# A change to a kernel

A Trainium2 kernel in raw Bass. Each change is traced through the code before it is run; then its result is given, and at the end why.

## The inputs

From the reference program:

~~~python
D_MODEL = 1024
BATCH = 1
SEQ = 256
DEPTH = 2
MLA_HEADS = 6
MLA_NOPE = 64
MLA_ROPE = 32
MLA_V = 64
MLA_Q_RANK = 256
MLA_KV_RANK = 128
ATTN_Q_BLOCK = 128
RET_HEADS = 5
RET_DK = 64
RET_DV = 64
RET_CHUNK = 128
MOBA_HEADS = 5
MOBA_DH = 64
MOBA_BLOCK = 256
MOBA_TOPK = 3
MOBA_Q_CHUNK = 64
ROPE_THETA = 10000.0
LN_EPS = 1e-5
RMS_EPS = 1e-6
D_FF = 2816
N_EXPERTS = 8
TOP_K = 2
D_FF_EXPERT = 3584
DN_ALPHA = (2 * DEPTH) ** 0.25
DN_BETA = (8 * DEPTH) ** -0.25
W_MLA_OUT = MLA_HEADS * MLA_V
W_RET_OUT = RET_HEADS * RET_DV
W_MOBA_OUT = MOBA_HEADS * MOBA_DH
MIX_WIDTH = W_MLA_OUT + W_RET_OUT + W_MOBA_OUT
IN_SIZES = (MLA_Q_RANK, MLA_KV_RANK, MLA_ROPE,
            RET_HEADS * RET_DK, RET_HEADS * RET_DK, RET_HEADS * RET_DV, RET_HEADS * RET_DV,
            MOBA_HEADS * MOBA_DH, MOBA_HEADS * MOBA_DH, MOBA_HEADS * MOBA_DH)
D_IN = sum(IN_SIZES)
N_DENSE = (DEPTH + 1) // 2
N_MOE = DEPTH // 2
DEPTH_2 = 1
N_MEM = 256
D_MIX = D_MODEL
D_SGU = D_MIX // 2
def setup_inputs(seed=0):
    out = dict(first_inputs(seed))
    for name, value in second_inputs(seed + 1).items():
        if name != "x":
            out[name + "_2"] = value
    return out
def setup_inputs(seed=0):
    import zlib
    import numpy as np
    out = dict(_drawn_inputs(seed))
    spreads = {}
    factors = {'q_norm_g': 8.0,
     'kv_norm_g': 4.52,
     'beta_mla': 5.297,
     'beta_moba': 7.538,
     'ffn1_norm_2': 6.266,
     'mix_norm_2': 3.067,
     'sgu_ln_g_2': 8.0,
     'sgu_ln_b_2': 8.0,
     'out_norm_a_2': 5.529,
     'out_norm_b_2': 5.196,
     'cross_norm_2': 8.0,
     'mem_norm_2': 8.0,
     'ffn2_norm_2': 8.0,
     'final_norm_2': 2.755}
    for name, (base, spread) in spreads.items():
        noise = np.random.default_rng([zlib.crc32(name.encode()), seed]).standard_normal(out[name].shape)
        drawn = base * np.exp(spread * noise) if base else spread * noise
        out[name] = __import__('jax').numpy.asarray(drawn.astype(out[name].dtype))
    for name, factor in factors.items():
        out[name] = (out[name] * factor).astype(out[name].dtype)
    return out
~~~

## The kernel

This version passes the check below. Parts that the changes do not touch are left out, as marked.

~~~python
from contextlib import ExitStack
from math import lcm
import numpy as np
import concourse.bass as bass
from concourse import mybir
ALU = mybir.AluOpType
ACT = mybir.ActivationFunctionType
F32 = mybir.dt.float32
F32R = mybir.dt.float32r
I32 = mybir.dt.int32
AX = mybir.AxisListType.X
P = 128
T = 2
S = T * P
D = 1024
KD = D // P
CW = 2048
RAW = 6
SPLIT = 3
LEAD = SPLIT - 1
GATING_ROOTS_AT, GATING_SCALE_AT = 3, 5
FU = 256
UNROLL = lcm(RAW, SPLIT, 3) // 3
LB = 3 * UNROLL
DEPTH = 2
ALPHA = (2 * DEPTH) ** 0.25
# ... lines 27 to 33 left out
X_H, X_D = 4, 256
# ... lines 35 to 38 left out
D_FF, D_FFE, NE = 2816, 3584, 8
U_FF = D_FF // FU
# ... lines 41 to 60 left out
STEPS_BY_GROUP = {2: {2: 0, 3: 1, 4: 2}, 3: {1: 3, 2: 4, 3: 5, 4: 6}, 4: {1: 7, 2: 8, 3: 9, 4: 10},
                  5: {1: 11, 2: 12, 3: 13, 4: 14}}
ROTATE_AT = {3: 1, 7: 2}
# ... lines 64 to 69 stand in the diff
CONST_AT, CONST_W = {}, 0
for _name, _w in CONST_PARTS:
    CONST_AT[_name] = (CONST_W, CONST_W + _w)
    CONST_W += _w
COLS = {}
# ... lines 75 to 77 left out
    COLS[_name] = _n
    _n += _w
NCOL = _n
# ... lines 81 to 91 left out
AT, WIDTH = {}, []
for _name, _ws in STREAM:
    AT[_name] = len(WIDTH)
# ... lines 95 to 100 left out
_ffns = [("f0", U_FF), ("f2", U_FF), ("f3", U_FF)]
RAISED = {
# ... lines 103 to 111 stand in the diff
    + [(n, T) for n in ("mix2", "nmem", "ncross", "xo")],
    "mv": [("emb", 1)] + _by_layer(("ln1_", 1), ("ln2_", 1)),
    "pj": _by_layer(("in", 6), ("o", 3)) + [("in2", 5), ("out2", 2), ("wk", 6), ("wv", 2), ("wq", 6), ("xo", 2)],
# ... lines 115 to 120 left out
    RAISED[_k] = [("at0", len(WORK)), ("at1", len(WORK)), ("dil", DIL_H)]
for _k in ("tq", "qk"):
    RAISED[_k] = [("at0", len(UNITS)), ("at1", len(UNITS)), ("dil", DIL_H)]
for _k in ("mx", "p", "tp", "ri"):
    RAISED[_k] = [("at0", sum(SOFT)), ("at1", sum(SOFT)), ("dil", DIL_H)]
# ... lines 126 to 129 left out
    RAISED[_k] = [(n, _c * u) for n, u in _ffns]
# ... lines 131 to 137 left out
class Chunk:
    def __init__(self, base, it=0):
        self.raw = base % RAW
        self.split = base % SPLIT
        self.width = WIDTH[base]
        self.base = base
        self.n = base + LB * it
        self.landed = 16 * (base // RAW + 1) + (16 * (LB // RAW)) * it
def in_chunk(l, c):
    return AT[f"in{l}"] + c if c < 4 else AT[f"inb{l}"] + c - 4
# ... lines 148 to 152 left out
def program(nc, stream, x_in, mem_in, pos_in, consts, route_in, cols_in, rows_in, ws_in, out):
    with ExitStack() as ctx:
# ... lines 155 to 157 left out
        def sem(name):
            if name not in sems:
                sems[name] = ctx.enter_context(nc.semaphore(name))
            return sems[name]
        def at(stage, kind, count):
            if stage == "f1" and kind in UNIT_KINDS:
                return sem(f"f1_{kind}"), count
            return sem(kind), count + before(stage, kind)
        def unit_sem(stage, kind):
            return sem(f"f1_{kind}" if stage == "f1" else kind)
# ... lines 168 to 178 left out
        whi = sb("whi", [P, SPLIT, CW], F32R)
        wlo = sb("wlo", [P, SPLIT, CW], F32R)
        x = sb("resid", [P, T, D])
        r = sb("r", [P, T, D])
        xth = sb("xth", [P, KD, S], F32R)
        xtl = sb("xtl", [P, KD, S], F32R)
# ... lines 185 to 193 left out
        bc = sb("bc", [P, 2, D])
        cst = sb("cst", [P, CONST_W])
        cols = sb("cols", [P, NCOL])
        bn = sb("bn", [P, 2, 6])
        mv = sb("mv", [P, T, 2])
# ... lines 199 to 201 left out
        ss = sb("ss", [P, 4])
        sd = sb("sd", [P, 4])
        rstd = sb("rstd", [P, 4])
        gs = sb("gs", [P, 4, 16])
        eps = sb("eps", [P, 2])
# ... lines 207 to 209 left out
        small = sb("small", [P, 8, 16])
        lg = sb("lg", [P, 8, T, NE])
        posi = sb("posi", [P, T], I32)
        rot = sb("rot", [P, 6, T, 8])
        ps = [ctx.enter_context(nc.psum_tensor(f"ps{b}", [P, 512], F32)) for b in range(8)]
# ... lines 215 to 217 left out
        ident = const("ident")
# ... lines 219 to 227 left out
        earlier, ones, slots, zeros = (route[:, n, :] for n in range(4))
# ... lines 229 to 242 left out
        used = sem("used")
        def f32(ap):
            return ap.bitcast(F32)
# ... lines 246 to 279 left out
            pool.dma_start(ident, consts[:, CONST_AT["ident"][0]:CONST_AT["ident"][1]]).then_inc(sem("ident_in"), 16)
            pool.dma_start(cols[:, :], cols_in).then_inc(sem("cols_in"), 16)
            pool.wait_ge(*at("emb", "x", 1))
            pool.dma_start(cst[:, 0:CONST_AT["ident"][0]], consts[:, 0:CONST_AT["ident"][0]]).then_inc(sem("const_in"), 16)
            pool.dma_start(posi[:, :], pos_in).then_inc(sem("pos_in"), 16)
            chained = [0]
            def link(ins):
                chained[0] += 1
                ins.then_inc(sem("pool_chain"), 1)
                pool.wait_ge(sem("pool_chain"), chained[0])
# ... lines 290 to 323 left out
        def _(pe):
            def mm3(o, ah, al, bh, bl, start, stop):
                pe.matmul(o, ah, bh, start=start, stop=False, skip_group_check=True)
                pe.matmul(o, ah, bl, start=False, stop=False, skip_group_check=True)
                return pe.matmul(o, al, bh, start=False, stop=stop, skip_group_check=True)
            def chunk(c):
                pe.wait_ge(lo_done, c.n + 1)
            def split_done(stage, k):
                pe.wait_ge(*at(stage, "xt", (k // 2 + 1) * dict(RAISED["xt"])[stage] // (KD // 2)))
            def transpose_x(stage, src, kn=KD, banks=(0, 1, 2, 3), ready=None):
                for t in range(T):
                    pe.wait_ge(*(ready(t) if ready else at(stage, "x", t + 1)))
                    for k in range(kn):
                        m = pe.transpose(ps[banks[k // 2]][:, (k % 2) * S + t * P:(k % 2) * S + (t + 1) * P],
# ... lines 338 to 346 stand in the diff
                    for j in range(chunks):
                        c = Chunk(n)
                        n += 1
                        chunk(c)
                        wh = whi[:, c.split, 0:per * width].rearrange("p (k n) -> p k n", k=per)
                        wl = wlo[:, c.split, 0:per * width].rearrange("p (k n) -> p k n", k=per)
                        for t in range(T):
                            if j == 0:
                                free(g, t)
                            for k in range(per):
                                kk = j * per + k
# ... lines 358 to 362 left out
                            if j == chunks - 1 and t < T - 1:
                                m.then_inc(sem("pj"), 1)
                        m.then_inc(used, 1)
            def project_t(name, stage, ready, free):
                for g in range(2):
                    for j in range(2):
                        c = Chunk(AT[name] + 2 * g + j)
                        chunk(c)
                        wh = whi[:, c.split, :].rearrange("p (k n) -> p k n", k=4)
                        wl = wlo[:, c.split, :].rearrange("p (k n) -> p k n", k=4)
                        for q in range(4):
# ... lines 374 to 377 left out
                            for k in range(4):
                                kk = 4 * j + k
                                if g == 0 and q == 0:
                                    split_done(ready, kk)
                                m = mm3(ps[4 * g + q][:, 0:S], wh[:, k, q * P:(q + 1) * P], wl[:, k, q * P:(q + 1) * P],
                                        xth[:, kk, :], xtl[:, kk, :], start=(kk == 0), stop=(kk == 7))
# ... lines 384 to 392 stand in the diff
                        wl = wlo[:, c.split, :].rearrange("p (k n) -> p k n", k=4)
# ... lines 394 to 401 stand in the diff
                def down(c, u, first, last):
                    chunk(c)
                    pe.wait_ge(*at(name, "ht", u + 1))
                    wh = whi[:, c.split, :].rearrange("p (k n) -> p k n", k=2)
                    wl = wlo[:, c.split, :].rearrange("p (k n) -> p k n", k=2)
                    for t in range(T):
                        for n in range(2):
                            for k in range(2):
# ... lines 410 to 416 stand in the diff
                    pe.wait_ge(*at(name, "hu", 2 * u + 2))
                    for t in range(T):
                        for k in range(2):
                            m = pe.transpose(ps[2][:, k * S + t * P:k * S + (t + 1) * P], hs[:, t, k * P:(k + 1) * P], ident)
                    m.then_inc(unit_sem(name, "ut"), 1)
                def unit(u, base, it, first):
# ... lines 423 to 429 stand in the diff
                with pe.Fori(0, loops) as it:
                    for j in range(UNROLL):
# ... lines 432 to 435 left out
            def experts():
                first_chunk = AT["f1"]
# ... lines 438 to 443 left out
                def gate_up(q, a, b):
                    for j, c in enumerate((a, b)):
                        chunk(c)
                        wh = whi[:, c.split, :].rearrange("p (k n) -> p k n", k=4)
                        wl = wlo[:, c.split, :].rearrange("p (k n) -> p k n", k=4)
                        for k in range(4):
                            kk = 4 * j + k
                            m = mm3(ps[0][:, :], xth[:, kk, q * P:(q + 1) * P], xtl[:, kk, q * P:(q + 1) * P],
                                    wh[:, k, :], wl[:, k, :], start=(kk == 0), stop=(kk == 7))
                        m.then_inc(used, 1)
# ... lines 454 to 577 left out
            def mixer(l, xt_stage):
# ... lines 579 to 587 left out
                def in_part(g, j, t):
                    c = Chunk(in_chunk(l, 2 * g + j))
                    width = IN_WIDTHS[g]
                    if t == 0:
                        chunk(c)
                    if j == 0:
                        free_in(g, t)
                    wh = whi[:, c.split, 0:4 * width].rearrange("p (k n) -> p k n", k=4)
# ... lines 596 to 603 stand in the diff
                    if t == 0 and j == 1:
                        m.then_inc(sem("pj"), 1)
                    if t == 1:
                        m.then_inc(used, 1)
                def latent(stage, width, ks, bank, free):
                    c = Chunk(AT[stage])
                    chunk(c)
                    kn = ks[1] - ks[0]
                    wh = whi[:, c.split, 0:c.width].rearrange("p (k n) -> p k n", k=kn)
                    wl = wlo[:, c.split, 0:c.width].rearrange("p (k n) -> p k n", k=kn)
# ... lines 614 to 622 left out
                    m.then_inc(used, 1)
# ... lines 624 to 703 left out
                def turn_mix(part):
# ... lines 705 to 712 left out
                    m.then_inc(sem("tr"), 1)
                def o_part(c, t, n, ks, col, width):
                    wh = whi[:, c.split, 0:width * len(ks)].rearrange("p (k n) -> p k n", k=len(ks))
                    wl = wlo[:, c.split, 0:width * len(ks)].rearrange("p (k n) -> p k n", k=len(ks))
                    for j, kk in enumerate(ks):
                        pe.wait_ge(*at(f"mix{l}", "xt", next(b for a, b, _ in MIX_TURNS if kk < b)))
# ... lines 719 to 721 left out
                def o_latent(n, t):
# ... lines 723 to 727 left out
                    if (n, t) == (1, 1):
                        pe.wait_ge(*at(hd, "qk", len(UNITS)))
# ... lines 730 to 737 stand in the diff
                in_part(1, 1, 1)
                pe.wait_ge(*at(f"lat{l}", "xt", 1))
                latent(f"uq{l}", 288, (0, 2), lambda t, part: UQ_BANKS[2 * t + part], free_uq)
                pe.wait_ge(*at(f"lat{l}", "xt", 2))
# ... lines 742 to 764 left out
                m.then_inc(used, 1)
                for part in (3, 4):
                    turn_mix(part)
                for t in range(T):
# ... lines 769 to 771 left out
                    if t == T - 1:
                        m.then_inc(used, 1)
                    chunk(d)
                    for n in range(2):
# ... lines 776 to 818 stand in the diff
                if g == 4:
                    pe.wait_ge(*at("in2", f"ev{t}", (5, 1)[t]))
# ... lines 821 to 849 left out
            for i in range(X_H + 2):
# ... lines 851 to 869 left out
                if 1 <= i < X_H + 1:
                    n = i - 1
                    pe.wait_ge(sem("x_p"), n + 1)
                    for b in range(4):
                        m = pe.transpose(ps[4 + n % 2][:, b * P:(b + 1) * P], prob[:, n % 2, b * P:(b + 1) * P], ident)
                    m.then_inc(sem("x_tp"), 1)
# ... lines 876 to 883 stand in the diff
            chained = [0]
            def link(ins):
                chained[0] += 1
                ins.then_inc(sem("act_chain"), 1)
                act.wait_ge(sem("act_chain"), chained[0])
            def hi(c):
                act.wait_ge(landed[c.raw], c.landed)
                if not (isinstance(c.n, int) and c.n < SPLIT):
                    act.wait_ge(used, c.n - SPLIT + 1)
                act.activation(whi[:, c.split, 0:c.width], raw[:, c.raw, 0:c.width], ACT.Copy).then_inc(hi_done, 1)
            def advance(upto):
                while cursor[0] <= min(upto, NCHUNK - 1):
                    hi(Chunk(cursor[0]))
                    cursor[0] += 1
            def split_x(stage, gain=None, kn=KD, dst=xth, banks=(0, 1, 2, 3)):
                for b in range((kn + 1) // 2):
                    act.wait_ge(*at(stage, "tr", b + 1))
                    ks = range(2 * b, min(2 * b + 2, kn))
                    if gain is None:
                        act.activation(dst[:, 2 * b:2 * b + 2, :], ps[banks[b]][:, :].rearrange("p (k s) -> p k s", k=2),
                                       ACT.Copy).then_inc(sem("xh"), 1)
                        continue
# ... lines 906 to 919 stand in the diff
                        act.wait_ge(*tile_ready(t))
                    link(act.activation(junk[:, t, :], src[:, t, :], ACT.Square, accum_out=ss[:, t:t + 1]))
                    act.activation(sd[:, t:t + 1], ss[:, t:t + 1], ACT.Sqrt, bias=eps[:, 1:2], scale=1.0 / D).then_inc(
                        sem("sd"), 1)
            def evac(stage, g, t, dst, width, bank, func=ACT.Copy, scale=1.0):
                act.wait_ge(*group_done(stage, g, t))
                act.activation(dst, ps[bank][:, 0:width], func, scale=scale).then_inc(sem("ev0"), 1)
# ... lines 927 to 931 left out
            def ffn(name, units, scaled=None):
                first_chunk = AT[name]
                def unit(u, base, it, chunks):
# ... lines 935 to 939 left out
                    for t in range(T):
                        act.activation(sg[:, t, :], ps[t][:, 0:FU], ACT.Silu,
                                       scale=rstd[:, t:t + 1] if scaled else 1.0).then_inc(unit_sem(name, "sg"), 1)
# ... lines 943 to 1034 left out
                            sem("sd"), 1)
            def mixer(l):
# ... lines 1037 to 1051 left out
                                       scale=cols[:, COLS[f"mix{l}"] + k:COLS[f"mix{l}"] + k + 1]).then_inc(sem("xh"), 1)
# ... lines 1053 to 1086 left out
                for t in range(T):
                    for part in range(2):
                        if (t, part) == (1, 1):
                            act.wait_ge(used, AT[f"uq{l}"] + 1)
                        else:
                            act.wait_ge(sem("uq_done"), 3 * l + 2 * t + part + 1)
                        act.activation(qc[:, t, 3 * part:3 * part + 3, :],
                                       ps[UQ_BANKS[2 * t + part]][:, 0:288].rearrange("p (h d) -> p h d", h=3),
                                       ACT.Copy).then_inc(sem("ev"), 1)
# ... lines 1096 to 1103 left out
                squares(f"moba{l}", [(r[:, t, O_MOBA:D], h[:, t, C_PAIR:C_PAIR + 320], ss[:, 2 + t:3 + t]) for t in range(T)])
                advance(AT[f"o{l}"] + 4)
# ... lines 1106 to 1120 stand in the diff
                    for t in range(T):
                        act.activation(lg[:, 1, t, :], lg[:, 0, t, :], ACT.Exp, bias=small[:, 0, t:t + 1]).then_inc(
# ... lines 1123 to 1125 left out
                else:
# ... lines 1127 to 1129 left out
                    with act.If(overfull == 0):
                        experts()
# ... lines 1132 to 1149 stand in the diff
                if g == 0:
                    act.wait_ge(*at("nmix", "rs", 1))
# ... lines 1152 to 1155 left out
            last = AT["in2"] + 9
            act.wait_ge(sem("sgu_var"), 1)
            act.activation(gs[:, 2, :], gs[:, 1, :], ACT.Sqrt, bias=eps[:, 0:1], scale=1.0 / HD).then_inc(sem("sd"), 1)
            act.wait_ge(sem("ws_tr"), 1)
            for b in range(2):
                act.activation(wst[:, 4 * b:4 * b + 4, :], ps[4 + b][:, :].rearrange("p (g j) -> p g j", g=4),
                               ACT.Copy).then_inc(sem("ws_t"), 1)
# ... lines 1163 to 1167 left out
            act.activation(sd[:, 2:4], ss[:, 2:4], ACT.Sqrt, bias=eps[:, 1:2], scale=1.0 / 512).then_inc(sem("sd"), 1)
# ... lines 1169 to 1179 left out
            for g in range(2):
                advance(AT["wv"] + 2 * g + 1 + LEAD)
                if g == 1:
                    act.wait_ge(used, AT["wv"] + 4)
                    split_x("ncross", COLS["cross"], banks=(4, 5, 6, 7))
                evac("wv", g, 0, xv[:, 0, 512 * g:512 * g + 512], 512, 2 * g)
            for j in range(KD):
                advance(AT["wq"] + 2 * (j // 4) + 1 + LEAD)
                act.wait_ge(*tile_done("wq", j))
                act.activation(qt[:, j, :], ps[j][:, 0:S], ACT.Copy).then_inc(sem("ev"), 1)
            last = AT["wq"] + 3
            for i in range(X_H):
# ... lines 1192 to 1194 left out
                for t in range(T):
                    m = act.activation(prob[:, i % 2, t * S:(t + 1) * S], ps[2 + i % 2][:, t * S:(t + 1) * S], ACT.Exp,
                                       bias=nmax[:, i, t:t + 1], scale=X_D ** -0.5, accum_out=rsum[:, i, t:t + 1])
                m.then_inc(sem("x_p"), 1)
# ... lines 1199 to 1205 stand in the diff
        @block.vector
        def _(dve):
            cursor = [0]
            chained = [0]
            def link(ins):
                chained[0] += 1
                ins.then_inc(sem("dve_chain"), 1)
                dve.wait_ge(sem("dve_chain"), chained[0])
            def lo(c):
                dve.wait_ge(hi_done, c.n + 1)
                dve.tensor_tensor(wlo[:, c.split, 0:c.width], raw[:, c.raw, 0:c.width], f32(whi[:, c.split, 0:c.width]),
                                  ALU.subtract).then_inc(lo_done, 1)
            def advance(upto):
                while cursor[0] <= min(upto, NCHUNK - 1):
                    lo(Chunk(cursor[0]))
                    cursor[0] += 1
            def split_x(stage, gain=None, kn=KD, dsth=xth, dstl=xtl, banks=(0, 1, 2, 3)):
                for b in range((kn + 1) // 2):
                    if gain is None:
                        dve.wait_ge(*at(stage, "xh", b + 1))
                        dve.tensor_tensor(dstl[:, 2 * b:2 * b + 2, :], ps[banks[b]][:, :].rearrange("p (k s) -> p k s", k=2),
                                          f32(dsth[:, 2 * b:2 * b + 2, :]), ALU.subtract).then_inc(sem("xt"), 1)
                        continue
                    n = min(2 * b + 2, kn)
                    dve.wait_ge(*at(stage, "xh", n))
                    for k in range(2 * b, n):
                        m = dve.scalar_tensor_tensor(out=dstl[:, k, :], in0=ps[banks[b]][:, (k % 2) * S:(k % 2 + 1) * S],
                                                     scalar=cols[:, gain + k:gain + k + 1], in1=f32(dsth[:, k, :]),
# ... lines 1234 to 1260 stand in the diff
                    p = ps[4 + 2 * t + n][:, :]
                    if b == 1.0:
                        m = dve.scalar_tensor_tensor(out=dst[:, t, cut], in0=x[:, t, cut], scalar=float(a), in1=p,
                                                     op0=ALU.mult, op1=ALU.add)
                    else:
                        m = dve.scalar_tensor_tensor(out=dst[:, t, cut], in0=p, scalar=float(b), in1=x[:, t, cut],
                                                     op0=ALU.mult, op1=ALU.add)
                    m.then_inc(sem("resid"), 1)
                dve.wait_ge(*at(stage, "resid", 2 * t + 2))
            def residual(stage, done, b, first_tile=None):
                if first_tile:
                    dve.wait_ge(*first_tile)
                    sums(stage, x, 1.0, b, 0)
                dve.wait_ge(*done)
                for t in range(1 if first_tile else 0, T):
                    sums(stage, x, 1.0, b, t)
# ... lines 1277 to 1434 left out
            def mixer(l):
# ... lines 1436 to 1495 left out
                                                 in1=f32(xth[:, k, :]), op0=ALU.mult, op1=ALU.subtract).then_inc(sem("xt"), 1)
# ... lines 1497 to 1558 left out
                dve.wait_ge(used, AT[f"ukv{l}"] + 1)
# ... lines 1560 to 1573 left out
                    if i == 17:
                        split_mix(2)
                scale(f"moba{l}", 2, O_MOBA, D)
# ... lines 1577 to 1597 stand in the diff
                        mine = lg[:, 0, t].unsqueeze(2).to_broadcast([P, NE, NE])
                        other = lg[:, 0, t].unsqueeze(1).to_broadcast([P, NE, NE])
                        dve.tensor_tensor(lg3[:, 0, t], other, mine, ALU.is_gt)
# ... lines 1601 to 1607 left out
                    dve.tensor_scalar(lg[:, 3], lg[:, 2], 2.0, None, ALU.is_lt).then_inc(sem("rt_sel"), 1)
# ... lines 1609 to 1613 left out
                    for t in range(T):
                        link(dve.tensor_scalar(lg[:, 5, t], lg[:, 4, t], small[:, 2, t:t + 1], None, ALU.mult))
# ... lines 1616 to 1625 stand in the diff
                    n = cursor[0]
                    with dve.If(overfull == 0):
                        experts()
                        dve.wait_ge(sem("e_sc"), NE)
                    with dve.Else():
                        cursor[0] = n
                        ffn("f1", U_MOE, gated=True)
# ... lines 1633 to 1643 stand in the diff
            link(dve.tensor_copy(small[:, 3, 0:T], posi[:, :]))
            for t in range(T):
# ... lines 1646 to 1653 left out
            link(dve.scalar_tensor_tensor(out=red, in0=turns, scalar=-p1, in1=ang, op0=ALU.mult, op1=ALU.add))
            link(dve.scalar_tensor_tensor(out=red, in0=turns, scalar=-p2, in1=red, op0=ALU.mult, op1=ALU.add))
# ... lines 1656 to 1663 stand in the diff
            link(dve.tensor_scalar(cosr, rot[:, 5], -2.0, 1.0, ALU.mult, ALU.add))
            for g in range(5):
                advance(AT["in2"] + 2 * g + 1 + LEAD)
                if g >= 2:
                    if g == 2:
                        dve.wait_ge(*at("nmix", "rs", 1))
# ... lines 1670 to 1736 left out
            for i in range(X_H + 2):
# ... lines 1738 to 1757 left out
                        if n == X_H - 1:
                            m.then_inc(sem("x"), 1)
# ... lines 1760 to 1767 stand in the diff
            for t in range(T):
                dve.wait_ge(*at("fin", "sd", t + 1))
# ... lines 1770 to 1819 left out
    def ffn(name, gate, up, down):
        units = gate.shape[0] * gate.shape[2] // FU
        per = units // gate.shape[0]
        first_chunk = AT[name]
        for u in range(units):
            e, c = u // per, (u % per) * FU
            gu = np.concatenate([gate[e, :, c:c + FU].reshape(KD, P, FU), up[e, :, c:c + FU].reshape(KD, P, FU)], axis=2)
            v = gu.transpose(1, 0, 2)
            first = first_chunk + max(3 * u - 1, 0)
            big[first] = v[:, 0:4].reshape(P, CW)
            big[first + 1] = v[:, 4:8].reshape(P, CW)
            last = first_chunk + (3 * u + 4 if u < units - 1 else 3 * u + 2)
            big[last] = down[e, c:c + FU].reshape(2, P, D).transpose(1, 0, 2).reshape(P, CW)
# ... lines 1833 to 1900 left out
~~~

## The check

Each version is built for the chip and then run in the instruction-level simulator with its race detector on. The run must end, and the outputs must be finite and agree with the reference within bounds. A version can fail by a data race, a semaphore race, a deadlock, NaN or inf, wrong values, a read of memory that it has not written, or a refusal by the build. The simulator fills memory that was never written with NaN and refuses most reads of bytes that still belong to an earlier tile.

## Change 1, to the kernel above

~~~diff
--- before.py
+++ after.py
@@ -64,6 +64,7 @@
 MLA_SQUARES_AT, SUMS_AT, GATES_AT, NORM_AT = 11, 12, 15, 16
 MIX_TURNS = ((0, 2, 4), (2, 3, 5), (3, 5, 0), (5, 7, 1), (7, 8, 2))
 B_TQ, B_S, B_TP, B_O = 7, 0, 1, 2
+X_TURNS = ((2, 3), (6, 7))
 CONST_PARTS = [("ret", RET_H * S), ("moba", MOBA_H * 384), ("mla", 384), ("dil", 384), ("cos_a", T * 16),
                ("sin_a", T * 16), ("cos_b", T * 32), ("sin_b", T * 32), ("inv_freq", 8),
                ("tril", P), ("tri8", 64), ("ident", P)]
@@ -103,9 +104,9 @@
     "tr": [("emb", 4)] + _by_layer(("lat", 2), ("mix", 5), ("ln1_", 4), ("ln2_", 4), skip=("ln2_1",))
     + [(n, 4) for n in ("n1", "nmix", "mix2", "nmem", "ncross", "xo", "n2")],
     "xh": [("emb", 4)] + _by_layer(("lat", 3), ("mix", KD), ("ln1_", 4), ("ln2_", 4), skip=("ln2_1",))
-    + [(n, 4 if n == "xo" else KD) for n in ("n1", "nmix", "mix2", "nmem", "ncross", "xo", "n2")],
+    + [(n, {"xo": 4, "n1": T * KD, "nmix": T * KD, "n2": T * KD}.get(n, KD)) for n in ("n1", "nmix", "mix2", "nmem", "ncross", "xo", "n2")],
     "xt": [("emb", 4)] + _by_layer(("lat", 2), ("mix", KD), ("ln1_", 4), ("ln2_", 4), skip=("ln2_1",))
-    + [(n, 4 if n == "xo" else KD) for n in ("n1", "nmix", "mix2", "nmem", "ncross", "xo", "n2")],
+    + [(n, {"xo": 4, "n1": T * KD, "nmix": T * KD, "n2": T * KD}.get(n, KD)) for n in ("n1", "nmix", "mix2", "nmem", "ncross", "xo", "n2")],
     "sd": [("emb", T)] + _by_layer(("ln1_", T), ("ln2_", T))
     + [(n, 1 if n in ("sgu", "mixa", "mix2") else T) for n in ("sgu", "mixa", "mix2", "nmem", "ncross", "fin")],
     "x": [("emb", T)] + _by_layer(("lat", T), ("mix", 5), ("ln1_", T), ("ln2_", T))
@@ -338,9 +339,39 @@
                                          src[:, t, k * P:(k + 1) * P], ident)
                         if t == T - 1 and (k % 2 == 1 or k == kn - 1):
                             m.then_inc(sem("tr"), 1)
+            def turn_tile(stage, t, ready=None):
+                pe.wait_ge(*(ready(t) if ready else at(stage, "x", t + 1)))
+                for k in range(KD):
+                    m = pe.transpose(ps[X_TURNS[t][k // 4]][:, (k % 4) * P:(k % 4 + 1) * P], x[:, t, k * P:(k + 1) * P], ident)
+                    if k % 4 == 3:
+                        m.then_inc(sem("tr"), 1)
+            def tile_split(stage, t, k):
+                per = dict(RAISED["xt"])[stage] // T
+                pe.wait_ge(*at(stage, "xt", t * per + (k + 1 if per == KD else k // 4 + 1)))
             def project(name, stage, ah, al, groups, kn, bank, ready, free, turned_in_course=None):
                 n = AT[name]
+                if name == "in2":
+                    for t in range(T):
+                        turn_tile(ready, t, lambda t: at("f2", "resid", 2 * t + 2))
+                        for j in range(2):
+                            c = Chunk(n + j)
+                            if t == 0:
+                                chunk(c)
+                            wh = whi[:, c.split, :].rearrange("p (k n) -> p k n", k=4)
+                            wl = wlo[:, c.split, :].rearrange("p (k n) -> p k n", k=4)
+                            for k in range(4):
+                                kk = 4 * j + k
+                                tile_split(ready, t, kk)
+                                m = mm3(ps[bank(0, t)][:, :], ah[:, kk, t * P:(t + 1) * P], al[:, kk, t * P:(t + 1) * P],
+                                        wh[:, k, :], wl[:, k, :], start=(kk == 0), stop=(kk == kn - 1))
+                            if t == T - 1:
+                                m.then_inc(used, 1)
+                        if t == 0:
+                            m.then_inc(sem("pj"), 1)
+                    n += 2
                 for g, (width, chunks) in enumerate(groups):
+                    if g == 0 and name == "in2":
+                        continue
                     if g == 1 and turned_in_course:
                         transpose_x(*turned_in_course)
                     per = kn // chunks
@@ -384,9 +415,24 @@
                             if j == 1 and q < 3:
                                 m.then_inc(sem("pj"), 1)
                         m.then_inc(used, 1)
-            def ffn(name, units, ready=None):
+            def ffn(name, units, stage=None, ready=None):
                 first_chunk = AT[name]
-                def gate_up(a, b, ready=None):
+                def first_gate_up(a, b):
+                    for t in range(T):
+                        turn_tile(stage, t, ready)
+                        for j, c in enumerate((a, b)):
+                            if t == 0:
+                                chunk(c)
+                            wh = whi[:, c.split, :].rearrange("p (k n) -> p k n", k=4)
+                            wl = wlo[:, c.split, :].rearrange("p (k n) -> p k n", k=4)
+                            for k in range(4):
+                                kk = 4 * j + k
+                                tile_split(stage, t, kk)
+                                m = mm3(ps[t][:, :], xth[:, kk, t * P:(t + 1) * P], xtl[:, kk, t * P:(t + 1) * P],
+                                        wh[:, k, :], wl[:, k, :], start=(kk == 0), stop=(kk == 7))
+                            if t == T - 1:
+                                m.then_inc(used, 1)
+                def gate_up(a, b):
                     for j, c in enumerate((a, b)):
                         chunk(c)
                         wh = whi[:, c.split, :].rearrange("p (k n) -> p k n", k=4)
@@ -394,8 +440,6 @@
                         for t in range(T):
                             for k in range(4):
                                 kk = 4 * j + k
-                                if ready and t == 0:
-                                    split_done(ready, kk)
                                 m = mm3(ps[t][:, :], xth[:, kk, t * P:(t + 1) * P], xtl[:, kk, t * P:(t + 1) * P],
                                         wh[:, k, :], wl[:, k, :], start=(kk == 0), stop=(kk == 7))
                         m.then_inc(used, 1)
@@ -410,7 +454,7 @@
                                 m = mm3(ps[4 + 2 * t + n][:, :], hth[:, k, t * P:(t + 1) * P], htl[:, k, t * P:(t + 1) * P],
                                         wh[:, k, n * 512:(n + 1) * 512], wl[:, k, n * 512:(n + 1) * 512],
                                         start=first and k == 0, stop=last and k == 1)
-                        if last and t == 0 and name in ("f2", "f3"):
+                        if last and t == 0 and name != "f1":
                             m.then_inc(sem(f"first_tile_{name}"), 1)
                     m.then_inc(used, 1)
                 def turn(u):
@@ -423,7 +467,7 @@
                     gate_up(Chunk(base, it), Chunk(base + 1, it))
                     down(Chunk(base + 2, it), u - 1, first, False)
                     turn(u)
-                gate_up(Chunk(first_chunk), Chunk(first_chunk + 1), ready)
+                (first_gate_up if stage else gate_up)(Chunk(first_chunk), Chunk(first_chunk + 1))
                 turn(0)
                 unit(1, first_chunk + 2, 0, True)
                 loops = (units - 3) // UNROLL
@@ -596,8 +640,8 @@
                     wl = wlo[:, c.split, 0:4 * width].rearrange("p (k n) -> p k n", k=4)
                     for k in range(4):
                         kk = 4 * j + k
-                        if g == 0 and t == 0:
-                            split_done(xt_stage, kk)
+                        if g == 0:
+                            tile_split(xt_stage, t, kk)
                         m = mm3(ps[in_bank(g, t)][:, 0:width], xth[:, kk, t * P:(t + 1) * P],
                                 xtl[:, kk, t * P:(t + 1) * P], wh[:, k, :], wl[:, k, :], start=(kk == 0),
                                 stop=(kk == KD - 1))
@@ -730,8 +774,10 @@
                     m = o_part(c, t, n, range(0, 3), 0, 512)
                     if t == 1:
                         m.then_inc(used, 1)
-                for j, t in ((0, 0), (0, 1), (1, 0), (1, 1)):
-                    in_part(0, j, t)
+                for t in range(T):
+                    turn_tile(xt_stage, t)
+                    for j in range(2):
+                        in_part(0, j, t)
                 for j, t in ((0, 0), (0, 1), (1, 0)):
                     in_part(1, j, t)
                 transpose_x(f"lat{l}", h, kn=3, banks=(0, 1))
@@ -776,43 +822,39 @@
                         m = o_part(d, t, n, range(7, 8), 512 * n, 1024)
                         m.then_inc(used if (t, n) == (1, 1) else sem("pj"), 1)
             pe.wait_ge(sem("ident_in"), 16)
-            transpose_x("emb", x)
             xt_stage = "emb"
             for l in range(DEPTH):
                 mixer(l, xt_stage)
-                transpose_x(f"ln1_{l}", x)
                 if l == 1:
                     c = Chunk(AT["router"])
                     chunk(c)
-                    split_done("ln1_1", KD - 1)
-                    for t in range(T):
+                    for t in range(T):
+                        turn_tile("ln1_1", t)
                         for k in range(KD):
-                            m = mm3(ps[3][:, t * NE:(t + 1) * NE], xth[:, k, t * P:(t + 1) * P],
+                            tile_split("ln1_1", t, k)
+                            m = mm3(ps[4][:, t * NE:(t + 1) * NE], xth[:, k, t * P:(t + 1) * P],
                                     xtl[:, k, t * P:(t + 1) * P], whi[:, c.split, k * NE:(k + 1) * NE],
                                     wlo[:, c.split, k * NE:(k + 1) * NE], start=(k == 0), stop=(k == KD - 1))
                     m.then_inc(used, 1)
                 if l == 0:
                     ffn("f0", U_FF, "ln1_0")
-                    transpose_x("ln2_0", x)
                     xt_stage = "ln2_0"
                     continue
                 pe.wait_ge(sem("rt_sel"), 1)
                 pe.wait_ge(sem("route_in"), 16)
                 sel = lg[:, 3]
-                pe.matmul(ps[3][:, 32:40], earlier, sel[:, 0], start=True, stop=True)
-                pe.matmul(ps[3][:, 40:48], earlier, sel[:, 1], start=True, stop=False)
-                pe.matmul(ps[3][:, 40:48], ones, sel[:, 0], start=False, stop=True)
-                pe.matmul(ps[3][:, 48:56], ones, sel[:, 0], start=True, stop=False)
-                pe.matmul(ps[3][:, 48:56], ones, sel[:, 1], start=False, stop=True).then_inc(sem("rt_rank"), 1)
+                pe.matmul(ps[4][:, 32:40], earlier, sel[:, 0], start=True, stop=True)
+                pe.matmul(ps[4][:, 40:48], earlier, sel[:, 1], start=True, stop=False)
+                pe.matmul(ps[4][:, 40:48], ones, sel[:, 0], start=False, stop=True)
+                pe.matmul(ps[4][:, 48:56], ones, sel[:, 0], start=True, stop=False)
+                pe.matmul(ps[4][:, 48:56], ones, sel[:, 1], start=False, stop=True).then_inc(sem("rt_rank"), 1)
                 pe.wait_ge(sem("rt_flag"), 1)
                 overfull = pe.value_load(flag[0:1, 0:1], min_val=0, max_val=1)
                 with pe.If(overfull == 0):
                     experts()
                 with pe.Else():
                     ffn("f1", U_MOE)
-            transpose_x("n1", x, ready=lambda t: at("ln2_1", "x", t + 1))
-            ffn("f2", U_FF, "n1")
-            transpose_x("nmix", x, ready=lambda t: at("f2", "resid", 2 * t + 2))
+            ffn("f2", U_FF, "n1", lambda t: at("ln2_1", "x", t + 1))
             def free_in2(g, t):
                 if g in (2, 3):
                     pe.wait_ge(*at("in2", "ev0", 2 * g - 3 + t))
@@ -876,8 +918,7 @@
             transpose_x("xo", bc)
             project("xo", "xo", xth, xtl, [(512, 2)] * 2, KD, lambda g, t: 4 + 2 * t + g, "xo",
                     lambda g, t: None)
-            transpose_x("n2", x, ready=lambda t: at("xo", "resid", 2 * t + 2))
-            ffn("f3", U_FF, "n2")
+            ffn("f3", U_FF, "n2", lambda t: at("xo", "resid", 2 * t + 2))
         @block.scalar
         def _(act):
             cursor = [0]
@@ -906,14 +947,30 @@
                     for k in ks:
                         act.activation(dst[:, k, :], ps[banks[b]][:, (k % 2) * S:(k % 2 + 1) * S], ACT.Copy,
                                        scale=cols[:, gain + k:gain + k + 1]).then_inc(sem("xh"), 1)
-            def ln_roots(stage, ready):
+            def split_tile(stage, t, gain=None):
+                for k in range(KD):
+                    src = ps[X_TURNS[t][k // 4]]
+                    if k % 4 == 0:
+                        act.wait_ge(*at(stage, "tr", 2 * t + k // 4 + 1))
+                        if gain is None:
+                            act.activation(xth[:, k:k + 4, t * P:(t + 1) * P], src[:, :].rearrange("p (k s) -> p k s", k=4),
+                                           ACT.Copy).then_inc(sem("xh"), 1)
+                    if gain is not None:
+                        act.activation(xth[:, k, t * P:(t + 1) * P], src[:, (k % 4) * P:(k % 4 + 1) * P], ACT.Copy,
+                                       scale=cols[:, gain + k:gain + k + 1]).then_inc(sem("xh"), 1)
+            def layer_norm(stage, ready, upto=0, split=None):
+                split = split or (stage, None)
+                act.activation(sd[:, 3:4], eps[:, 0:1], ACT.Sqrt)
+                act.wait_ge(*at(stage, "mv", 1))
+                act.activation(sd[:, 0:1], mv[:, 0, 1:2], ACT.Sqrt, bias=eps[:, 0:1]).then_inc(sem("sd"), 1)
+                advance(upto)
+                split_tile(split[0], 0, split[1])
                 act.wait_ge(*ready)
                 link(act.activation(x[:, 1, :], r[:, 1, :], ACT.Copy, accum_out=ss[:, 0:1]))
                 link(act.activation(ss[:, 1:2], ss[:, 0:1], ACT.Copy, scale=-1.0 / D))
-                act.wait_ge(*at(stage, "mv", 1))
-                act.activation(sd[:, 0:1], mv[:, 0, 1:2], ACT.Sqrt, bias=eps[:, 0:1]).then_inc(sem("sd"), 1)
                 link(act.activation(x[:, 1, :], r[:, 1, :], ACT.Square, bias=ss[:, 1:2], accum_out=ss[:, 2:3]))
                 act.activation(sd[:, 1:2], ss[:, 2:3], ACT.Sqrt, bias=eps[:, 0:1], scale=1.0 / D).then_inc(sem("sd"), 1)
+                split_tile(split[0], 1, split[1])
             def rms_roots(stage, tile_ready, junk, src):
                 for t in range(T):
                     if tile_ready:
@@ -1106,15 +1163,12 @@
                 split_mix(3)
                 split_mix(4)
             act.wait_ge(sem("eps_set"), 2)
-            ln_roots("emb", (sem("x_in1"), 16))
-            advance(LEAD - 1)
-            split_x("emb")
+            layer_norm("emb", (sem("x_in1"), 16), LEAD - 1)
             act.wait_ge(sem("cols_in"), 16)
             for l in range(DEPTH):
                 mixer(l)
-                advance(AT[f"o{l}"] + 4 + LEAD)
-                ln_roots(f"ln1_{l}", at(f"o{l}", "resid", 4))
-                split_x(f"ln1_{l}")
+                advance(AT[f"o{l}"] + 5)
+                layer_norm(f"ln1_{l}", at(f"o{l}", "resid", 4), AT[f"o{l}"] + 6)
                 if l == 1:
                     advance(AT["router"] + LEAD)
                     act.wait_ge(sem("rt_max"), 1)
@@ -1132,18 +1186,20 @@
                     with act.Else():
                         cursor[0] = n
                         ffn("f1", U_MOE)
-                ln_roots(f"ln2_{l}", at(f"f{l}", "resid", 4))
                 if l == 0:
-                    split_x(f"ln2_{l}")
+                    advance(in_chunk(1, 1))
+                    layer_norm("ln2_0", at("f0", "resid", 4))
+                else:
+                    layer_norm("ln2_1", at("f1", "resid", 4), 0, ("n1", COLS["ffn1"]))
             def rms_of_x(stage, before):
                 rms_roots(stage, lambda t: at(before, "resid", 2 * t + 2), r, x)
-            split_x("n1", COLS["ffn1"])
             squares_of_x("n1", lambda t: at("ln2_1", "x", t + 1))
             ffn("f2", U_FF, "n1")
             act.wait_ge(sem("angle"), 1)
             act.activation(rot[:, 4], rot[:, 2], ACT.Sin).then_inc(sem("sines"), 1)
             act.activation(rot[:, 5], rot[:, 2], ACT.Sin, scale=0.5).then_inc(sem("sines"), 1)
-            split_x("nmix", COLS["in2"])
+            for t in range(T):
+                split_tile("nmix", t, COLS["in2"])
             squares_of_x("nmix", lambda t: at("f2", "resid", 2 * t + 2))
             for g in range(5):
                 advance(AT["in2"] + 2 * g + 1 + LEAD)
@@ -1199,7 +1255,8 @@
                 advance(last + 1 + i if i < SPLIT else 0)
             split_x("xo")
             advance(AT["xo"] + 3 + LEAD)
-            split_x("n2", COLS["ffn2"])
+            for t in range(T):
+                split_tile("n2", t, COLS["ffn2"])
             squares_of_x("n2", lambda t: at("xo", "resid", 2 * t + 2))
             ffn("f3", U_FF, "n2")
             rms_of_x("fin", "f3")
@@ -1234,27 +1291,44 @@
                                                      op0=ALU.mult, op1=ALU.subtract)
                         if kn == KD or k % 2 == 1 or k == kn - 1:
                             m.then_inc(sem("xt"), 1)
-            def layer_norm(stage, row, tile):
-                for t in range(T):
-                    tile(t)
+            def split_tile(stage, t, gain=None):
+                per = dict(RAISED["xh"])[stage] // T
+                for k in range(KD):
+                    src, cut = ps[X_TURNS[t][k // 4]], slice(t * P, (t + 1) * P)
+                    if gain is None:
+                        if k % 4 == 0:
+                            dve.wait_ge(*at(stage, "xh", t * per + k // 4 + 1))
+                            dve.tensor_tensor(xtl[:, k:k + 4, cut], src[:, :].rearrange("p (k s) -> p k s", k=4),
+                                              f32(xth[:, k:k + 4, cut]), ALU.subtract).then_inc(sem("xt"), 1)
+                        continue
+                    if k % 4 == 0:
+                        dve.wait_ge(*at(stage, "xh", t * per + k + 4))
+                    dve.scalar_tensor_tensor(out=xtl[:, k, cut], in0=src[:, (k % 4) * P:(k % 4 + 1) * P],
+                                             scalar=cols[:, gain + k:gain + k + 1], in1=f32(xth[:, k, cut]),
+                                             op0=ALU.mult, op1=ALU.subtract).then_inc(sem("xt"), 1)
+            def layer_norm(stage, row, tile, upto=0, split=None):
+                split = split or (stage, None)
+                def normed_tile(t, mean, sign):
+                    link(dve.scalar_tensor_tensor(out=r[:, t, :], in0=r[:, t, :], scalar=mean, in1=bc[:, 0, :],
+                                                  op0=sign, op1=ALU.mult))
+                    dve.wait_ge(*at(stage, "sd", t + 1))
+                    link(dve.reciprocal(rstd[:, t:t + 1], sd[:, t:t + 1]))
+                    dve.scalar_tensor_tensor(out=x[:, t, :], in0=r[:, t, :], scalar=rstd[:, t:t + 1], in1=bc[:, 1, :],
+                                             op0=ALU.mult, op1=ALU.add).then_inc(sem("x"), 1)
+                tile(0)
                 for a in range(2):
                     m = dve.bn_stats(bn[:, a, :], r[:, 0, 512 * a:512 * a + 512])
                 link(m)
                 dve.bn_aggr(mv[:, 0, :], bn[:, :, :].rearrange("p a s -> p (a s)")).then_inc(sem("mv"), 1)
                 dve.wait_ge(*at(stage, "mv", 1))
                 dve.wait_ge(sem(f"rows{row}"), 16)
-                for t in range(T):
-                    if t == 0:
-                        mean, sign = mv[:, 0, 0:1], ALU.subtract
-                    else:
-                        mean, sign = ss[:, 1:2], ALU.add
-                        dve.wait_ge(*at(stage, "sd", T))
-                    link(dve.scalar_tensor_tensor(out=r[:, t, :], in0=r[:, t, :], scalar=mean, in1=bc[:, 0, :],
-                                                  op0=sign, op1=ALU.mult))
-                    dve.wait_ge(*at(stage, "sd", t + 1))
-                    link(dve.reciprocal(rstd[:, t:t + 1], sd[:, t:t + 1]))
-                    dve.scalar_tensor_tensor(out=x[:, t, :], in0=r[:, t, :], scalar=rstd[:, t:t + 1], in1=bc[:, 1, :],
-                                             op0=ALU.mult, op1=ALU.add).then_inc(sem("x"), 1)
+                normed_tile(0, mv[:, 0, 0:1], ALU.subtract)
+                tile(1)
+                split_tile(split[0], 0, split[1])
+                advance(upto)
+                dve.wait_ge(*at(stage, "sd", T))
+                normed_tile(1, ss[:, 1:2], ALU.add)
+                split_tile(split[0], 1, split[1])
             def sums(stage, dst, a, b, t):
                 for n in range(2):
                     cut = slice(512 * n, 512 * n + 512)
@@ -1577,21 +1651,20 @@
                 advance(AT[f"o{l}"] + 4)
                 split_mix(3)
                 split_mix(4)
-            layer_norm("emb", 0, lambda t: dve.wait_ge(sem(f"x_in{t}"), 16))
-            split_x("emb")
-            advance(LEAD - 1)
+            layer_norm("emb", 0, lambda t: dve.wait_ge(sem(f"x_in{t}"), 16), LEAD - 1)
             dve.wait_ge(sem("cols_in"), 16)
             dve.wait_ge(sem("const_in"), 16)
             for l in range(DEPTH):
                 mixer(l)
-                advance(AT[f"o{l}"] + 4 + LEAD)
-                dve.wait_ge(used, AT[f"o{l}"] + 5)
-                layer_norm(f"ln1_{l}", 2 + 4 * l, lambda t: sums(f"o{l}", r, ALPHA, 1.0, t))
-                split_x(f"ln1_{l}")
+                advance(AT[f"o{l}"] + 5)
+                def output_sums(t):
+                    dve.wait_ge(*(at(f"o{l}", "pj", 2) if t == 0 else (used, AT[f"o{l}"] + 5)))
+                    sums(f"o{l}", r, ALPHA, 1.0, t)
+                layer_norm(f"ln1_{l}", 2 + 4 * l, output_sums, AT[f"o{l}"] + 6)
                 if l == 1:
                     advance(AT["router"] + LEAD)
                     dve.wait_ge(used, AT["router"] + 1)
-                    link(dve.tensor_copy(lg[:, 0], ps[3][:, 0:T * NE].rearrange("p (t e) -> p t e", t=T)))
+                    link(dve.tensor_copy(lg[:, 0], ps[4][:, 0:T * NE].rearrange("p (t e) -> p t e", t=T)))
                     dve.tensor_reduce(small[:, 0, 0:T], lg[:, 0], AX, ALU.max, negate=True).then_inc(sem("rt_max"), 1)
                     tri8 = const("tri8").rearrange("p (e f) -> p e f", e=NE)
                     for t in range(T):
@@ -1616,10 +1689,10 @@
                         link(dve.tensor_copy(gexp[:, :, t].rearrange("p (e n) -> p e n", e=NE),
                                              lg[:, 5, t].unsqueeze(2).to_broadcast([P, NE, U_MOE // 2 // NE])))
                     dve.wait_ge(sem("rt_rank"), 1)
-                    link(dve.scalar_tensor_tensor(out=lg[:, 6], in0=ps[3][:, 32:48].rearrange("p (t e) -> p t e", t=T), scalar=1.0,
+                    link(dve.scalar_tensor_tensor(out=lg[:, 6], in0=ps[4][:, 32:48].rearrange("p (t e) -> p t e", t=T), scalar=1.0,
                                                   in1=lg[:, 3], op0=ALU.add, op1=ALU.mult))
                     link(dve.tensor_scalar(lg[:, 6], lg[:, 6], -1.0, None, ALU.add))
-                    link(dve.tensor_reduce(small[:, 4, 0:1], ps[3][:, 48:56], AX, ALU.max))
+                    link(dve.tensor_reduce(small[:, 4, 0:1], ps[4][:, 48:56], AX, ALU.max))
                     link(dve.tensor_scalar(flag[:, :], small[:, 4, 0:1], float(P), None, ALU.is_gt))
                     dve.sem_inc(sem("rt_flag"), 1)
                     overfull = dve.value_load(flag[0:1, 0:1], min_val=0, max_val=1)
@@ -1633,11 +1706,12 @@
                         dve.wait_ge(used, AT["f1"] + 3 * U_MOE)
                 else:
                     ffn("f0", U_FF)
-                    dve.wait_ge(used, AT["f0"] + 3 * U_FF)
-                layer_norm(f"ln2_{l}", 4 + 4 * l, lambda t: sums(f"f{l}", r, ALPHA, 1.0, t))
-                if l == 0:
-                    split_x(f"ln2_{l}")
-            split_x("n1", COLS["ffn1"])
+                    advance(in_chunk(1, 1))
+                def ffn_sums(t):
+                    if l == 0:
+                        dve.wait_ge(*((sem("first_tile_f0"), 1) if t == 0 else (used, AT["f0"] + 3 * U_FF)))
+                    sums(f"f{l}", r, ALPHA, 1.0, t)
+                layer_norm(f"ln2_{l}", 4 + 4 * l, ffn_sums, 0, ("n1", COLS["ffn1"]) if l else None)
             ffn("f2", U_FF, scaled="n1")
             ang, turns, red = rot[:, 0], rot[:, 1], rot[:, 2]
             dve.wait_ge(sem("pos_in"), 16)
@@ -1656,8 +1730,12 @@
             link(dve.scalar_tensor_tensor(out=red, in0=turns, scalar=-p3, in1=red, op0=ALU.mult, op1=ALU.add))
             lim = 3.1415925
             dve.tensor_scalar(red, red, lim, -lim, ALU.min, ALU.max).then_inc(sem("angle"), 1)
-            residual("f2", (used, AT["f2"] + 3 * U_FF), 0.5, (sem("first_tile_f2"), 1))
-            split_x("nmix", COLS["in2"])
+            dve.wait_ge(sem("first_tile_f2"), 1)
+            sums("f2", x, 1.0, 0.5, 0)
+            dve.wait_ge(used, AT["f2"] + 3 * U_FF)
+            sums("f2", x, 1.0, 0.5, 1)
+            for t in range(T):
+                split_tile("nmix", t, COLS["in2"])
             dve.wait_ge(sem("sines"), 2)
             cosr, sinr = rot[:, 3], rot[:, 4]
             link(dve.tensor_tensor(rot[:, 5], rot[:, 5], rot[:, 5], ALU.mult))
@@ -1760,8 +1838,12 @@
                 advance(last + 1 + i if i < SPLIT else 0)
             split_x("xo")
             advance(AT["xo"] + 3 + LEAD)
-            residual("xo", (used, AT["xo"] + 4), 1.0)
-            split_x("n2", COLS["ffn2"])
+            dve.wait_ge(*at("xo", "pj", 2))
+            sums("xo", x, 1.0, 1.0, 0)
+            dve.wait_ge(used, AT["xo"] + 4)
+            sums("xo", x, 1.0, 1.0, 1)
+            for t in range(T):
+                split_tile("n2", t, COLS["ffn2"])
             ffn("f3", U_FF, scaled="n2")
             residual("f3", (used, AT["f3"] + 3 * U_FF), 0.5, (sem("first_tile_f3"), 1))
             dve.wait_ge(sem("rows11"), 16)
~~~

### Trace

1. Hunks, in order.
- `X_TURNS`: tile 0 in banks 2, 3 and tile 1 in banks 6, 7.
- `RAISED`: `xh`/`xt` of n1, nmix, n2 become 16; `tr` stays 4.
- PE: `turn_tile`, `tile_split`; `project` runs group 0 of in2 tile by tile; `first_gate_up`; `first_tile_f0` added; `in_part` waits per tile and its g=0 order changes; router and rank matmuls move from `ps[3]` to `ps[4]`; seven `transpose_x` calls go.
- Act: `split_tile`; `ln_roots` becomes `layer_norm` with a dummy Sqrt into `sd[:, 3:4]` and moved `advance` calls.
- DVE: `split_tile`; `layer_norm` interleaves the tiles; `output_sums`, `ffn_sums` and the xo sums start tile 0 early, the f2 sums are written out in the order they had; reads move to `ps[4]`.

2. Counts. `turn_tile` raises `tr` at k=3 and k=7, so 2 per tile and 4 per stage. Without gain Act raises `xh` at k=0 and k=4: 2 per tile, total 4. With gain it raises 8 per tile, total 16. DVE does the same for `xt`. `tile_split` has `per` = 2 or 8. For ln1_0, t=1, k=5 it waits for 2+1+1 = 4; for n1, t=1, k=7 for 8+8 = 16. DVE's gain wait at t=1, k=4 is 8+4+4 = 16, so Act has left bank 7 before DVE enters it. These agree with `RAISED`.

3. Are banks 6 and 7 free for tile 1? At ln1 and ln2, `sums` reads `ps[4 + 2 * t + n]`, so tile 1 reads 6, 7 and ends with `dve.wait_ge(*at(stage, "resid", 2 * t + 2))`. `normed_tile(1, ...)` follows, and `turn_tile` waits for x 2. At nmix and n2 it waits for resid 4. The FFN's first down into 6, 7 follows the t=1 `tile_split` waits.

4. Banks 2 and 3: the FFN's later `turn(0)` writes `ps[2]` only after all tile-0 `xt` waits. The last mix turn uses bank 2, and `o_part` waited for its split. `first_gate_up` accumulates in `ps[0]` and `ps[1]`, apart from all four turn banks.

5. Does in2's or the mixer's first group collide with banks 6, 7? `in_bank` and in2's bank lambda are left out. `free_in2` has g=2 wait for `ev0` 1+t and g=3 for 3+t, which suits a rotation 4, 5, 6, 7 with group 0 in 4, 5, though it does not prove it. The printed lines show no collision.

6. Early sums. `m.then_inc(used if (t, n) == (1, 1) else sem("pj"), 1)` raises `pj` at (0,0), (0,1), (1,0). So `at(f"o{l}", "pj", 2)` means both halves of tile 0 are done. In xo, bank is `4 + 2 * t + g` and `pj` is raised once per group at t=0; the value 2 covers banks 4 and 5. `first_tile_f0` is raised once, in the one call with `last`, and f1 is excluded. While DVE reads 4, 5, PE writes 6, 7: other banks, so the bank-collision rule of the Trainium skill's PSUM page is kept.

7. Can Act overwrite `xth` while o or gate matmuls still read it? The Trainium skill's TensorE page states that matmuls complete in program order. `tr` is raised by a transpose issued behind those readers, and Act waits for `tr`. DVE waits for `xh` before `xtl`. The writes for t=1 hit other columns than the t=0 matmuls read.

8. Layer-norm waits. DVE: sums 0, mv, normed 0 (needs sd 1), sums 1, split 0, advance, sd 2, normed 1, split 1. Act: mv, sd 1, advance, split 0, resid 4 (or x_in1), three linked steps, sd 2, split 1. PE: turn 0 after x 1, matmuls, turn 1 after x 2. Act's split 0 needs turn 0, which needs only x 1. Resid 4 is raised before DVE's split 0. No cycle here. Act's scratch write to `x[:, 1, :]` comes after resid 4, hence after sums 1 read it, and the DVE writes r tile 1 after sd 2.

9. Dummy `sd[:, 3:4]`: the only reader of column 3 is the mix2 reciprocal, behind all the layer norms. The next meaningful write to column 3 is Act's own, many chain waits later. `eps` is set by `act.wait_ge(sem("eps_set"), 2)`.

10. New demand: tile 0's matmuls need both first chunks split before `turn_tile(1)`, and `used` rises only at t=1. SPLIT is 3, so both chunks fit. Emb: `LEAD - 1` = 1, chunks 0 and 1. ln1_0: advance to AT[o]+5 before and +6 inside; `hi(AT+6)` waits for `used` AT+4, raised by the o matmuls. DVE does `lo(AT+6)` after split 0, which itself needs only turn 0. Layer 1: router is at AT+5, as the same pattern shows. ln2_0: `advance(in_chunk(1, 1))` on both engines; the second hi waits for all but the last f0 chunk. n2: `advance(AT["xo"] + 3 + LEAD)` reaches f3's second chunk.

11. The same question for n1 and nmix: could PE wait for chunk in2+1 while Act sits in `split_tile("nmix", 1)`, which needs `turn_tile(1)` behind those matmuls? Nothing printed between `ffn("f2", ...)` and the split advances, and `layer_norm("ln2_1", ..., 0, ...)` advances nothing. It hinges on the hidden ends of Act's and DVE's `ffn` and `experts`. The cap `min(upto, NCHUNK - 1)` makes sense only if an advance runs past the stream's end, and f3 is the last user; the printed `+ LEAD` calls fit that. With a lead of 2 past the last chunk, in2+1 and f2+1 are split in time. The explicit call for f0 leaves a doubt, but no printed line shows a cycle.

12. Reordered `in_part(0, ...)`: (j0,t0), (j1,t0), (j0,t1), (j1,t1). `pj` rises at (1,0), `used` at t=1 for j=0 then j=1, in stream order. In2 likewise raises one `pj` and two `used`; `n += 2` precedes the skip.

13. Router in `ps[4]`: its first matmul follows x 1, hence sums 0's reads of bank 4. The t=1 `start` clears written-bits over the bank, but t=0's group is finished. The rank matmuls wait for `rt_sel`, and experts or f1 write bank 4 only after `rt_flag`, raised behind the chained reads.

14. Act's and DVE's PSUM operands are F32 with one PSUM input each; transposes write F32. Each new matmul fits one bank.

15. Weighing: counts, banks and waits close in the printed code. The riskiest new access is tile 1's turn into 6, 7, closed by the resid wait in `sums`. The remaining risk is a deadlock at n1 or nmix if `ffn` leaves less than two chunks of lead, then the hidden group-0 banks. The forecast is a pass.

Verdict before the run: it passes the check (chance of passing: 66 in 100).

### Result

The version deadlocked.

~~~text
DeadlockException: Deadlock detected!
simulate(): machine quiescent with 28 timeline(s) still parked — deadlock:
  core 0 I-11995: parked on SemWait { wait: SyncWait { sync_type: semaphore, id: 197, ant_name: Some("xh"), wait_mode: sem_ge_imm, wait_value: Some(50), wait_reg: None }, receive_overhead_ns: 7 }
  core 0 I-12669: parked on SemWait { wait: SyncWait { sync_type: semaphore, id: 107, ant_name: Some("lo_done"), wait_mode: sem_ge_reg, wait_value: None, wait_reg: Some("SP_tmp_283") }, receive_overhead_ns: 0 }
  core 0 I-533: parked on SemWait { wait: SyncWait { sync_type: semaphore, id: 120, ant_name: Some("sq"), wait_mode: sem_ge_imm, wait_value: Some(7), wait_reg: None }, receive_overhead_ns: 35 }
[cut]
~~~

## Trying a fix

Step 11 asked for this cycle and let it pass. `xh` has 38 raises before n1, so 50 is DVE's 38 + 8 + 4, tile 1 of n1. Act needs `turn_tile(1)` first, which stands behind PE's `chunk` waits for AT["f2"] and AT["f2"] + 1. `layer_norm("ln2_1", ..., 0, ...)` advances neither; the parked `lo_done` wait fits that.

~~~diff
--- before.py
+++ after.py
@@ -1191,9 +1191,10 @@
                     layer_norm("ln2_0", at("f0", "resid", 4))
                 else:
-                    layer_norm("ln2_1", at("f1", "resid", 4), 0, ("n1", COLS["ffn1"]))
+                    layer_norm("ln2_1", at("f1", "resid", 4), AT["f2"] + 1, ("n1", COLS["ffn1"]))
             def rms_of_x(stage, before):
                 rms_roots(stage, lambda t: at(before, "resid", 2 * t + 2), r, x)
             squares_of_x("n1", lambda t: at("ln2_1", "x", t + 1))
             ffn("f2", U_FF, "n1")
+            advance(AT["in2"] + 1)
             act.wait_ge(sem("angle"), 1)
             act.activation(rot[:, 4], rot[:, 2], ACT.Sin).then_inc(sem("sines"), 1)
@@ -1712,5 +1713,5 @@
                         dve.wait_ge(*((sem("first_tile_f0"), 1) if t == 0 else (used, AT["f0"] + 3 * U_FF)))
                     sums(f"f{l}", r, ALPHA, 1.0, t)
-                layer_norm(f"ln2_{l}", 4 + 4 * l, ffn_sums, 0, ("n1", COLS["ffn1"]) if l else None)
+                layer_norm(f"ln2_{l}", 4 + 4 * l, ffn_sums, AT["f2"] + 1 if l else 0, ("n1", COLS["ffn1"]) if l else None)
             ffn("f2", U_FF, scaled="n1")
             ang, turns, red = rot[:, 0], rot[:, 1], rot[:, 2]
@@ -1735,4 +1736,5 @@
             dve.wait_ge(used, AT["f2"] + 3 * U_FF)
             sums("f2", x, 1.0, 0.5, 1)
+            advance(AT["in2"] + 1)
             for t in range(T):
                 split_tile("nmix", t, COLS["in2"])
~~~

Both engines now split f2's and in2's first two chunks before the second tile's split. The second `hi` waits for `used` to cover all but the last chunk of the stage before, which PE reaches without those splits. `advance` skips chunks already done, and f2 then starts with the same lead as f0 and f3. The risk is the hidden cursor handling in `ffn` and `experts`, or a later fault; both seem smaller than the cured cycle. Chance of passing: 80 in 100.

The patched version passed the check.

The run confirms that f2's first two chunks were short of splits at n1; it was not made on a chip. It does not show whether one or both chunks were missing, nor that nmix needed the in2 hunks, which no run tested alone. The ends of `ffn` and `experts` are left out, so how far they advance is inferred from the two runs. The printed `lo_done` wait compares with a register, while PE's waits for AT["f2"] and AT["f2"] + 1 compare with constants. It is therefore another wait held up by the missing splits, and PE's own wait is not among the printed lines. The patch cures the fault and keeps every part of the change. It gives up some freedom of order: Act splits f2's chunks before tile 0 of n1.

## Why change 1 failed

The rule comes from the code: a `hi` or `lo` that PE needs before `turn_tile(stage, 1, ready)` may not stand behind a wait that only this turn can satisfy: on Act the wait for `tr`, on DVE the wait for the `xh` that follows from it. Before the change both tiles were transposed ahead of any f2 matmul, so `split_x("n1", COLS["ffn1"])` could finish first. A chip would hang too: the Trainium skill's page on debugging hangs lists unsatisfiable semaphore waits as a cause.

The trace in hindsight. Step 11 asked the right question and then closed it wrongly. It granted Act's and DVE's `ffn` "a lead of 2 past the last chunk" because `min(upto, NCHUNK - 1)` "makes sense only if an advance runs past the stream's end". A clamp says nothing about which caller reaches past the end, and the `+ LEAD` calls it cited stand at call sites outside `ffn`.

The printed lines pointed the other way. After `ffn("f0", U_FF)` the change adds `advance(in_chunk(1, 1))`, which would be redundant if `ffn` left two chunks ready. The l=1 branch has no such call, and its `layer_norm` gets `upto` 0. Step 8's "No cycle here" listed the PE matmuls between the two turns without the weight chunks they wait for. A smaller slip is step 1's "seven `transpose_x` calls go": the diff removes six.

Step 15 did rank this deadlock as the main remaining risk.

To carry over. When matmuls are moved between two transposes, check at each call site that every weight chunk they need is split by an earlier instruction on both splitting engines than the one waiting for the second transpose. An explicit `advance` at one site and none at its sibling is a reason to trace the sibling.
